# Feed-forward down-projection: nine Winograd block pairs instead of eight, earlier splitting of the fy operands, new tile tags for split operands, and a two-bank order for the output projection

A Trainium2 kernel in Tile, reviewed for correctness before it was run.

## The reference

~~~python
import math
import jax, jax.numpy as jnp
from jax import lax
import numpy as np
D_MODEL = 1024
BATCH = 1
SEQ = 512
DEPTH = 1
CHUNK = 64
H_A = 8
D_A = 64
H_I = 4
D_I = 64
TOPK_MAX = 256
SPARSE_Q_BLOCK = 32
H_B = 4
D_B = 64
DENSE_Q_BLOCK = 128
D_FF = ((8 * D_MODEL + 3 * 256 - 1) // (3 * 256)) * 256
RMS_EPS = 1e-6
MASK_VALUE = -1e30
W_QA = H_A * D_A
W_KA = H_A * D_A
W_VA = H_A * D_A
W_QB = H_B * 2 * D_B
W_KB = H_B * 2 * D_B
W_VB = H_B * 2 * D_B
W_QI = H_I * D_I
W_KI = D_I
W_WI = H_I
W_G = 2 * D_MODEL
_WIDTHS = [W_QA, W_KA, W_VA, W_QB, W_KB, W_VB, W_QI, W_KI, W_WI, W_G]
SPLITS = [int(v) for v in np.cumsum(_WIDTHS)[:-1]]
W_IN = int(sum(_WIDTHS))
kernel_name = 'hybrid_dsa_diffattn_gated_block'
def rms_norm(x, g):
    xf = x.astype(jnp.float32)
    y = xf * lax.rsqrt(jnp.mean(xf * xf, axis=-1, keepdims=True) + RMS_EPS)
    return (y * g.astype(jnp.float32)).astype(x.dtype)
def alibi_slopes(n):
    return jnp.asarray(2.0 ** (-8.0 * np.arange(1, n + 1) / n), dtype=jnp.float32)
def dsa_sparse_attention(q, k, v, q_idx, k_idx, w_idx):
    B, S = q.shape[0], q.shape[1]
    n_sel = min(TOPK_MAX, S // 4)
    nblk = S // SPARSE_Q_BLOCK
    slopes = alibi_slopes(H_A)
    key_chunk = jnp.arange(S) // CHUNK
    kif = k_idx.astype(jnp.float32)
    def to_blocks(a):
        return a.reshape((B, nblk, SPARSE_Q_BLOCK) + a.shape[2:]).swapaxes(0, 1)
    def block(args):
        i, qb, qib, wb = args
        t = i * SPARSE_Q_BLOCK + jnp.arange(SPARSE_Q_BLOCK)
        t_chunk = t // CHUNK
        admissible = key_chunk[None, :] <= t_chunk[:, None]
        logits = jnp.einsum('bqhd,bsd->bqhs', qib.astype(jnp.float32), kif)
        idx_score = jnp.einsum('bqh,bqhs->bqs', wb.astype(jnp.float32), jax.nn.relu(logits))
        idx_score = jnp.where(admissible[None], idx_score, -jnp.inf)
        _, sel = lax.top_k(idx_score, n_sel)
        valid = (sel // CHUNK) <= t_chunk[None, :, None]
        k_sel = jax.vmap(lambda kk, ii: kk[ii])(k, sel)
        v_sel = jax.vmap(lambda vv, ii: vv[ii])(v, sel)
        s = jnp.einsum('bqhd,bqkhd->bhqk', qb.astype(jnp.float32),
                       k_sel.astype(jnp.float32)) * (D_A ** -0.5)
        dist = jnp.abs(t[None, :, None] - sel).astype(jnp.float32)
        s = s - slopes[None, :, None, None] * dist[:, None]
        s = jnp.where(valid[:, None], s, MASK_VALUE)
        p = jax.nn.softmax(s, axis=-1)
        o = jnp.einsum('bhqk,bqkhd->bqhd', p, v_sel.astype(jnp.float32))
        return o.astype(q.dtype)
    out = lax.map(block, (jnp.arange(nblk), to_blocks(q), to_blocks(q_idx), to_blocks(w_idx)))
    return out.swapaxes(0, 1).reshape(B, S, H_A * D_A)
def differential_attention(q, k, v, lam, subln_g, lambda_init):
    B, S = q.shape[0], q.shape[1]
    nblk = S // DENSE_Q_BLOCK
    slopes = alibi_slopes(H_B)
    key_pos = jnp.arange(S)
    key_chunk = key_pos // CHUNK
    kf = k.astype(jnp.float32)
    vf = v.astype(jnp.float32)
    def block(args):
        i, qb = args
        t = i * DENSE_Q_BLOCK + jnp.arange(DENSE_Q_BLOCK)
        s = jnp.einsum('bqhmd,bshmd->bhmqs', qb.astype(jnp.float32), kf) * (D_B ** -0.5)
        dist = jnp.abs(t[:, None] - key_pos[None, :]).astype(jnp.float32)
        bias = -slopes[:, None, None, None] * dist[None, None]
        allowed = key_chunk[None, :] <= (t // CHUNK)[:, None]
        s = jnp.where(allowed, s + bias, MASK_VALUE)
        p = jax.nn.softmax(s, axis=-1)
        a = p[:, :, 0] - lam * p[:, :, 1]
        o = jnp.einsum('bhqs,bshe->bqhe', a, vf)
        o = rms_norm(o, subln_g) * (1.0 - lambda_init)
        return o.astype(q.dtype)
    qblk = q.reshape((B, nblk, DENSE_Q_BLOCK) + q.shape[2:]).swapaxes(0, 1)
    out = lax.map(block, (jnp.arange(nblk), qblk))
    return out.swapaxes(0, 1).reshape(B, S, H_B * 2 * D_B)
def setup_inputs(seed: int = 0) -> dict:
    key = jax.random.key(seed)
    ks = jax.random.split(key, 24)
    f32 = jnp.float32
    def w(k, shape, fan_in, gain=1.0):
        return jax.random.normal(k, shape, f32) * (gain * fan_in ** -0.5)
    def g(k, n):
        return 1.0 + 0.02 * jax.random.normal(k, (DEPTH, n), f32)
    return {
        'x': jax.random.normal(ks[0], (BATCH, SEQ, D_MODEL), f32),
        'c': jax.random.normal(ks[1], (BATCH, D_MODEL), f32),
        'w_ada': w(ks[2], (DEPTH, D_MODEL, 6 * D_MODEL), D_MODEL, 0.5),
        'b_ada': 0.02 * jax.random.normal(ks[3], (DEPTH, 6 * D_MODEL), f32),
        'norm1_g': g(ks[4], D_MODEL),
        'w_in': w(ks[5], (DEPTH, D_MODEL, W_IN), D_MODEL),
        'qn_a': g(ks[6], D_A),
        'kn_a': g(ks[7], D_A),
        'qn_b': g(ks[8], D_B),
        'kn_b': g(ks[9], D_B),
        'lam_q1': 0.1 * jax.random.normal(ks[10], (DEPTH, D_B), f32),
        'lam_k1': 0.1 * jax.random.normal(ks[11], (DEPTH, D_B), f32),
        'lam_q2': 0.1 * jax.random.normal(ks[12], (DEPTH, D_B), f32),
        'lam_k2': 0.1 * jax.random.normal(ks[13], (DEPTH, D_B), f32),
        'subln_g': g(ks[14], 2 * D_B),
        'w_up_a': w(ks[15], (DEPTH, H_A * D_A, D_MODEL), H_A * D_A),
        'w_up_b': w(ks[16], (DEPTH, H_B * 2 * D_B, D_MODEL), H_B * 2 * D_B),
        'w_o': w(ks[17], (DEPTH, D_MODEL, D_MODEL), D_MODEL),
        'norm2_g': g(ks[18], D_MODEL),
        'w_ff1': w(ks[19], (DEPTH, D_MODEL, D_FF), D_MODEL),
        'w_ff3': w(ks[20], (DEPTH, D_MODEL, D_FF), D_MODEL),
        'w_ff2': w(ks[21], (DEPTH, D_FF, D_MODEL), D_FF),
    }
def reference(x, c, w_ada, b_ada, norm1_g, w_in, qn_a, kn_a, qn_b, kn_b,
              lam_q1, lam_k1, lam_q2, lam_k2, subln_g, w_up_a, w_up_b, w_o,
              norm2_g, w_ff1, w_ff3, w_ff2):
    B, S = x.shape[0], x.shape[1]
    cs = jax.nn.silu(c)
    for l in range(DEPTH):
        lambda_init = 0.8 - 0.6 * math.exp(-0.3 * l)
        mod = cs @ w_ada[l] + b_ada[l]
        shift1, scale1, gate1, shift2, scale2, gate2 = jnp.split(mod, 6, axis=-1)
        h = rms_norm(x, norm1_g[l]) * (1.0 + scale1[:, None]) + shift1[:, None]
        proj = h @ w_in[l]
        qa, ka, va, qb, kb, vb, qi, ki, wi, gates = jnp.split(proj, SPLITS, axis=-1)
        qa = rms_norm(qa.reshape(B, S, H_A, D_A), qn_a[l])
        ka = rms_norm(ka.reshape(B, S, H_A, D_A), kn_a[l])
        va = va.reshape(B, S, H_A, D_A)
        y_a = dsa_sparse_attention(qa, ka, va, qi.reshape(B, S, H_I, D_I), ki, wi)
        qb = rms_norm(qb.reshape(B, S, H_B, 2, D_B), qn_b[l])
        kb = rms_norm(kb.reshape(B, S, H_B, 2, D_B), kn_b[l])
        vb = vb.reshape(B, S, H_B, 2 * D_B)
        lam = (jnp.exp(jnp.sum(lam_q1[l].astype(jnp.float32) * lam_k1[l].astype(jnp.float32)))
               - jnp.exp(jnp.sum(lam_q2[l].astype(jnp.float32) * lam_k2[l].astype(jnp.float32)))
               + lambda_init)
        y_b = differential_attention(qb, kb, vb, lam, subln_g[l], lambda_init)
        g_a, g_b = jnp.split(jax.nn.sigmoid(gates), 2, axis=-1)
        merged = g_a * (y_a @ w_up_a[l]) + g_b * (y_b @ w_up_b[l])
        x = x + gate1[:, None] * (merged @ w_o[l])
        h2 = rms_norm(x, norm2_g[l]) * (1.0 + scale2[:, None]) + shift2[:, None]
        ff = (jax.nn.silu(h2 @ w_ff1[l]) * (h2 @ w_ff3[l])) @ w_ff2[l]
        x = x + gate2[:, None] * ff
    return x
_drawn_inputs = setup_inputs
def setup_inputs(seed=0):
    import zlib
    import numpy as np
    out = dict(_drawn_inputs(seed))
    spreads = {}
    factors = {'norm1_g': 4.969,
     'qn_a': 8.0,
     'kn_a': 8.0,
     'qn_b': 8.0,
     'kn_b': 8.0,
     'lam_q1': 200.0,
     'lam_k1': 2.677,
     'lam_q2': 47.8,
     'lam_k2': 8.863,
     'subln_g': 24.622,
     'norm2_g': 8.0}
    for name, (base, spread) in spreads.items():
        noise = np.random.default_rng([zlib.crc32(name.encode()), seed]).standard_normal(out[name].shape)
        drawn = base * np.exp(spread * noise) if base else spread * noise
        out[name] = __import__('jax').numpy.asarray(drawn.astype(out[name].dtype))
    for name, factor in factors.items():
        out[name] = (out[name] * factor).astype(out[name].dtype)
    return out
~~~

## The kernel before

This version passed the check below.

Parts that the change does not touch are left out, as marked.

~~~python
import heapq
from contextlib import ExitStack, contextmanager
import numpy as np
import concourse.bass as bass
import concourse.tile as tile
from concourse import bass_isa, mybir
from concourse._compat import with_exitstack
F32 = mybir.dt.float32
BF16 = mybir.dt.bfloat16
F32R = mybir.dt.float32r
AF = mybir.ActivationFunctionType
ALU = mybir.AluOpType
AX = mybir.AxisListType
P = 128
S = 512
D = 1024
DFF = 2816
NB = 4
EPS = 1e-6
LAMBDA_INIT = 0.2
MASKED = -3.0e38
TAKEN = -3.4e38
BIG = 1.0e30
A_SLOPE = [2.0 ** -(h + 1) for h in range(8)]
B_SLOPE = [2.0 ** -(2 * (h + 1)) for h in range(4)]
C_T, C_SC, N_CST = 0, 512, 520
V_BS, V_BH, V_G1, V_BS2, V_BH2, V_G2, V_QA, V_KA, V_QB, V_KB, V_SUB, V_CC, V_EYE = 0, 8, 16, 24, 32, 40, 48, 49, 50, 51, 52, 53, 61
N_VEC = 61 + P
QUADS = ["qb0", "kb0", "vb0", "qb1", "kb1", "vb1", "qa0", "ka0", "va0", "qa1", "ka1", "va1"]
QCOL = {"qa": 0, "ka": 512, "va": 1024, "qb": 1536, "kb": 2048, "vb": 2560}
PROG = """scores s8 g0 qb1 vb0 B1 vb1 B0 g3 qa0 g13 g12 kb1 ka0 s9 s8 s9 B2 va0 s99 s8 qa1 g10 B3 g8 ka1 A2 A0 A3 va1
A1 l2 A4 A6 l2 g2 g9 g5 A5 l2 A7 u0 g1 l2 u1 k1 g11 k1 g14 k1 g7 k1 g15 k1 u2 k1 u3 k1 g4 k1 g6 u4 u5 u6 u7 l99 k99"""
PROG = PROG.split()
NP, FD = 8, 1
def _units():
    u = [("p", k) for k in range(8)]
    for w in PROG:
        if w in QUADS:
            u += [(w, 0), (w, 1)]
        elif w[0] == "g":
            u.append(("g", int(w[1:])))
        elif w[0] == "u":
            u.append(("up", int(w[1:])))
    u += [("o", k, h) for h in range(2) for k in range(4)]
    for j in range(22):
        u += [("f1", j), ("f3", j)]
    for k in range(NP):
        u += [("fe", k), ("fo", k)]
    for k in range(NP):
        u += [("go", k), ("gt", k)]
    u += [("f2", j) for j in range(2 * NP, 22)]
    return u
UNITS = _units()
UIX = {u: i for i, u in enumerate(UNITS)}
def _consts():
    c = np.zeros((P, N_CST), np.float32)
    p = np.arange(P)[:, None]
    u = np.arange(S)[None, :]
    t = np.abs(p + 384 - u).astype(np.float32)
    t[0:64, 448:512] = BIG
    c[:, C_T:C_T + S] = t
    for j in range(4):
        c[0:64, C_SC + j] = -0.125 / A_SLOPE[2 * j]
        c[64:128, C_SC + j] = -0.125 / A_SLOPE[2 * j + 1]
        c[:, C_SC + 4 + j] = -0.125 / B_SLOPE[j]
    return c
def _pack(inp):
    f = {k: np.asarray(v) for k, v in inp.items()}
    w_in = f["w_in"][0]
    def stat(w):
        k = w.shape[0] // P
        return w.reshape(k, P, w.shape[1]).transpose(1, 0, 2).reshape(P, -1)
    wun = np.zeros((len(UNITS), P, 1024), np.float32)
    for i, u in enumerate(UNITS):
        if u[0] == "p":
            w = w_in[128 * u[1]:128 * u[1] + 128]
            w = np.concatenate([w[:, 3072:3396], w[:, 1536:1792], w[:, 2048:2304]], axis=1)
        elif u[0] in QUADS:
            c = QCOL[u[0][:2]] + 256 * int(u[0][2])
            w = stat(w_in[512 * u[1]:512 * u[1] + 512, c:c + 256])
        elif u[0] == "g":
            c = 3396 + 128 * u[1]
            w = stat(w_in[:, c:c + 128])
        elif u[0] == "up":
            c = slice(128 * u[1], 128 * u[1] + 128)
            w = np.concatenate([stat(f["w_up_a"][0][:, c]), stat(f["w_up_b"][0][:, c])], axis=1)
        elif u[0] == "o":
            w = stat(f["w_o"][0][256 * u[1]:256 * u[1] + 256, 512 * u[2]:512 * u[2] + 512])
        elif u[0] == "f1":
            w = stat(f["w_ff1"][0][:, 128 * u[1]:128 * u[1] + 128])
        elif u[0] == "f3":
            w = stat(f["w_ff3"][0][:, 128 * u[1]:128 * u[1] + 128])
        elif u[0] in ("fe", "fo", "go"):
            j = 2 * u[1] + (u[0] != "fe")
            w = f["w_ff2"][0][128 * j:128 * j + 128, :]
        elif u[0] == "gt":
            w = f["w_ff2"][0][256 * u[1]:256 * u[1] + 128, 512:]
        elif u[0] == "f2":
            w = f["w_ff2"][0][128 * u[1]:128 * u[1] + 128, :]
        wun[i, :, :w.shape[1]] = w
    wa = f["w_ada"][0]
    sec = [wa[:, 1024 * i:1024 * i + 1024] for i in range(6)]
    ba = f["b_ada"][0].reshape(6, 1024)
    def tcol(i):
        return sec[i].T.reshape(8, P, 1024)
    adat = np.stack([np.stack([tcol(1), tcol(0)], axis=1), np.stack([tcol(4), tcol(3)], axis=1)])
    adar = np.stack([sec[2].reshape(8, P, 1024), sec[5].reshape(8, P, 1024)])
    vec = np.zeros((P, N_VEC), np.float32)
    def col(v):
        return v.reshape(8, P).T
    vec[:, V_BS:V_BS + 8] = col(ba[1])
    vec[:, V_BH:V_BH + 8] = col(ba[0])
    vec[:, V_G1:V_G1 + 8] = col(f["norm1_g"][0])
    vec[:, V_BS2:V_BS2 + 8] = col(ba[4])
    vec[:, V_BH2:V_BH2 + 8] = col(ba[3])
    vec[:, V_G2:V_G2 + 8] = col(f["norm2_g"][0])
    for c, n in ((V_QA, "qn_a"), (V_KA, "kn_a"), (V_QB, "qn_b"), (V_KB, "kn_b")):
        vec[:, c] = np.tile(f[n][0], 2)
    vec[:, V_SUB] = f["subln_g"][0]
# ... lines 120 to 132 left out
W_MOVE, L_MOVE, S_MOVE = 250, -200, -100
ON_DVE = ('f1', 'f3', 'f2', 'p', 'o', 'up') + tuple(('g', j) for j in (14, 7, 15, 4, 6))
NRAW, NW, NT = 4, 3, 36
DMA_LAG = 2000.0
PE_SLACK = 300.0
FS = 2
DUP_POOL = ('kb0', 'kb1', 'ka0')
HA = 4, 4, 4, 1
XS = (0, 1, 2)
ADA_TAG = "pt"
PC, XE, IB, H_MOVE, GT = 4, 4, 8, 40, 1
LA = 2
NS, NSX, NPT = 4, 6, 4
AI = (0, 1, 2, 3)
BI = (0, 1, 2, 3)
# ... lines 148 to 171 left out
class Buf(Ref):
# ... lines 173 to 177 left out
    def real(self):
        if self.tile is None:
            self.tile = self.pool.tile(self.shape, F32, name=self.name, tag=self.tag)
# ... lines 181 to 189 left out
class Order:
    HOP, FREE = 70.0, 200.0
    HOPS = {("PE", "PE"): 0, ("PE", "ACT"): 197, ("PE", "DVE"): 196, ("ACT", "ACT"): 153, ("ACT", "DVE"): 131, ("ACT", "PE"): 230,
            ("ACT", "POOL"): 159, ("DVE", "DVE"): 127, ("DVE", "ACT"): 128, ("DVE", "PE"): 256, ("DVE", "POOL"): 155,
            ("POOL", "DVE"): 60, ("POOL", "POOL"): 100, ("POOL", "PE"): 200, ("POOL", "ACT"): 100}
    BANKS = "mm", "sb", "tb"
    FIFO = ("raw", "whi", "wlo", "h", "m", "sx", "pt", "sb")
    def __init__(self):
        self.ops, self.shift = [], 0
    def op(self, eng, cost, fn, r=(), w=(), lat=0.0, also=(), after=(), table=None, port=False):
# ... lines 200 to 217 left out
        for x in w:
            if x.key is None:
                x.v.writes, x.v.reads = {None: [o]}, {}
            else:
                for k in x.key if isinstance(x.key, frozenset) else (x.key,):
                    x.v.writes[k] = [o]
                    x.v.reads.pop(k, None)
        deps.discard(o)
        o.need = len(deps)
# ... lines 227 to 240 left out
    def plan(self, slots):
# ... lines 242 to 244 left out
        for o in self.ops:
            for b in o.bufs:
                if b.tag in line and id(b) not in seen:
                    seen.add(id(b))
                    line[b.tag].append((o.prio, id(b)))
# ... lines 250 to 260 left out
        while heap:
            now = heap[0][0]
            while heap and heap[0][0] <= now:
                _, _, what, o = heapq.heappop(heap)
                if what == "ready":
                    heapq.heappush(ready[o.eng], (o.prio, len(out), id(o), o))
                elif what == "done":
                    for b in o.bufs:
                        b.left -= 1
                        if b.left == 0 and b.tag in free:
                            free[b.tag] += 1
            for e in engs:
# ... lines 273 to 276 left out
                while ready[e]:
                    x = heapq.heappop(ready[e])
                    new = {}
                    for b in x[3].bufs:
                        if id(b) not in taken and b.tag in free:
                            new[b.tag] = new.get(b.tag, 0) + 1
                    late = any(b.tag in line and id(b) not in taken and line[b.tag][-1] != id(b) for b in x[3].bufs)
                    if late or (e == "DVE" and x[3].port and port > now):
                        held.append(x)
                        continue
# ... lines 287 to 296 left out
                for b in pick.bufs:
                    if id(b) not in taken:
# ... lines 299 to 301 left out
                        if b.tag in line:
                            line[b.tag].pop()
                at[e] = now + pick.cost
                if pick.port:
                    if port > now:
                        at[e] += port - now
                    port = at[e]
                if pick.table is not None and pick.table != table:
                    table = pick.table
                    at[e] += 1290.0
# ... lines 312 to 315 left out
                n += 1
                heapq.heappush(heap, (pick.end + (self.HOP if e == "DMA" else self.FREE), n, "done", pick))
                n += 1
                for d in pick.then:
                    x = pick.end + self.HOPS.get((e, d.eng), self.HOP)
                    if d.eng == "PE" and e in ("ACT", "DVE", "POOL"):
                        x += PE_SLACK
                    if x > d.ready:
# ... lines 324 to 336 left out
def _body(ctx: ExitStack, tc: tile.TileContext, a, out):
    nc = tc.nc
    G = Order()
    pools, slots = {}, {}
    def pool(tag, shape, bufs, space=None):
        kw = {} if space is None else {"space": space}
        pools[tag] = (ctx.enter_context(tc.tile_pool(name="p" + tag, bufs=bufs, **kw)), shape)
# ... lines 344 to 347 left out
    def pair(tag, name):
        if tag in ("m", "pt"):
            b = new(tag, name)
            return b[:, 0:512].k(0), b[:, 512:1024].k(1)
        return new(tag, name), new(tag, name)
    cpool = ctx.enter_context(tc.tile_pool(name="const", bufs=1))
# ... lines 354 to 361 left out
    pool("s", [P, 512], NS)
    pool("sx", [P, 512], NSX)
    pool("pt", [P, 1024], NPT)
    pool("sm", [P, 16], 24)
    pool("mm", [P, 512], 4, bass.MemoryType.PSUM)
    pool("sb", [P, 512], 2, bass.MemoryType.PSUM)
    pool("tb", [P, 512], 2, bass.MemoryType.PSUM)
# ... lines 369 to 373 left out
    def act(o, i, n, f=AF.Copy, bias=None, scale=1.0, accum=None, also=(), after=()):
        def fn():
            if f == AF.Copy and bias is None and not isinstance(scale, Ref) and scale == 1.0:
                nc.scalar.copy(g(o), g(i))
            elif f == AF.Copy and bias is None:
                nc.scalar.mul(g(o), g(i), g(scale))
            else:
# ... lines 381 to 386 left out
        table = f if f in (AF.Exp, AF.Sigmoid, AF.Silu) else None
        k, psum = len(refs(bias, scale, accum)), isinstance(i.v, Bank)
        op = G.op("ACT", (52 if psum else 94) + 0.833 * n + 93 * k, fn, refs(i, bias, scale), refs(o, accum), also=also,
                  after=exps if f == AF.Sigmoid else after, table=table)
# ... lines 391 to 393 left out
    def dve(n, fast, fn, r, w, k=0, two=()):
        G.op("DVE", 69 + (0.52 if fast else 1.04) * n + 61 * k, fn, refs(*r), refs(*w),
             port=bool(two) and not any(isinstance(x.v, Bank) for x in two))
    def sub(o, i, j, n):
        dve(n, False, lambda: nc.vector.tensor_sub(g(o), g(i), g(j)), (i, j), (o,), two=(i, j))
# ... lines 399 to 433 left out
    def dma(o, src, kb, q="SP"):
        eng = {"SP": nc.sync, "ACT": nc.scalar, "POOL": nc.gpsimd}[q]
        G.op("DMA", max(300, kb * 2.55), lambda: eng.dma_start(g(o), src), (), (o,), lat=DMA_LAG)
    class Bank(Buf):
        def __init__(self, name, tag="mm"):
            super().__init__(pools[tag][0], tag, pools[tag][1], name)
            self.count = 0
        def mm(self, ap, lhsT, rhs, n):
            i = self.count
            self.count += 1
            G.op("PE", max(107, 13.4 + n / 2.4),
                 lambda: nc.tensor.matmul(g(ap), g(lhsT.r()), g(rhs.r()), start=i == 0, stop=i == self.count - 1), refs(lhsT, rhs), (ap,))
        def three(self, ap, wh, wl, mh, ml, n):
            self.mm(ap, wh, mh, n)
            self.mm(ap, wh, ml, n)
            self.mm(ap, wl, mh, n)
        def two(self, ap, q, qs, k, kl, ks, n):
            self.mm(ap, q[:, qs], k[:, ks], n)
            self.mm(ap, q[:, qs], kl[:, ks], n)
        def tr(self, ap, in_, idt):
            G.op("PE", 109, lambda: nc.tensor.transpose(g(ap), g(in_), g(idt)), refs(in_, idt), (ap,))
# ... lines 455 to 475 left out
    def split(u):
# ... lines 477 to 480 left out
        if u[0] == "fo":
            e, o = raws.pop(("fe", u[1]))[0], raws.pop(u)[0]
            (e0, e1), (o0, o1) = ([x[:, 512 * h:512 * h + 512].k(h) for h in range(2)] for x in (e, o))
            sub(e1, e1, e0, 512)
# ... lines 485 to 492 left out
        if u[0] == "gt":
            o, t = raws.pop(("go", u[1]))[0], raws.pop(u)[0][:, 0:512]
            sub(t, o[:, 512:1024], t, 512)
            for v, x, n in ((("go", u[1]), o, 1024), (u, t, 512)):
# ... lines 497 to 500 left out
            return
        t, n = raws.pop(u)
        if u[0] == "f2" and u[1] >= 19:
            hi, lo = ([new("t", "f2") for _ in range(2)] for _ in range(2))
            for h in range(2):
# ... lines 506 to 510 left out
        if u[0] == "p":
            lo = new("wlo", "wlo")
            for x, c, m in ((n, slice(324, 836), 512), (t, slice(0, 324), 324)):
                cp(hi[:, c].k(m), x, m)
                (sb if "p" in ON_DVE else psub)(lo[:, c].k(m), x, hi[:, c].k(m), m)
# ... lines 516 to 528 left out
    def take(u):
        ahead(UIX[u] + 1 + (LA if u[0] != "p" or u[1] > 6 else 0))
        return splits.pop(u)
    crow = new("raw", "crow")
    dma(crow[0:1, :], a["c"], 4)
# ... lines 534 to 541 left out
    for h in range(2):
        b = Bank("cs", "tb")
        G.op("PE", 860, lambda b=b, h=h: nc.tensor.matmul(g(b), g(ones[0:1, :]), g(crow[0:1, 512 * h:512 * h + 512]), start=True, stop=True),
             (ones, crow), (b,))
# ... lines 546 to 579 left out
    def hs_(x, k, n0=0, n1=512):
        if k == 0:
            w = 512 // PC
            return x[:, k, n0:n1].k(frozenset((0, p) for p in range(PC) if n0 < p * w + w and n1 > p * w))
        return x[:, k, n0:n1].k(k)
    def make_h(cb):
        b, f = Bank("xT", "tb"), new("t", "xT")
        pieces = PC if cb == 0 else 1
        n = 512 // pieces
        for p in range(pieces):
            for t in range(p * NB // pieces, (p + 1) * NB // pieces):
                b.tr(b[:, t * P:(t + 1) * P].k(p), xs[t][:, cb * P:(cb + 1) * P], ident)
            c = slice(p * n, p * n + n)
            act(f[:, c].k(p), b[:, c].k(p), n, AF.Identity, bias=one(hcol, cb), scale=one(acol, cb))
            h, l = (x[:, cb, c].k((0, p) if cb == 0 else cb) for x in (hh, hl))
# ... lines 595 to 597 left out
    def stat_mm(bank, w, k, c=None, m=128, n0=0, n1=512, key=None):
        c = k * P if c is None else c
        ws = slice(c, c + m)
        bank.three(bank[:m, 0:n1 - n0], w[0][:, ws].k(key), w[1][:, ws].k(key), hs_(hh, k, n0, n1), hs_(hl, k, n0, n1), n1 - n0)
    def quad_mm(banks, w, k, t, w0=None, key=None):
        bank = banks[t // 2]
        c = (t % 2) * 256
        w0 = (k % 4) * 256 if w0 is None else w0
        ws = slice(w0, w0 + 256)
        n0 = t * P
        bank.three(bank[:, c:c + 256], hs_(hh, k, n0, n0 + P), hs_(hl, k, n0, n0 + P), w[0][:, ws].k(key), w[1][:, ws].k(key), 256)
    gk, gtmp, sub8 = const(8, "gk"), const(2, "gtmp"), const(1, "sub8")
    def make_gains():
# ... lines 611 to 616 left out
    HALF = slice(0, 64), slice(64, 128)
# ... lines 618 to 628 left out
    def quad_out(name, banks):
# ... lines 630 to 662 left out
        for pr in range(2):
            b = Bank("qkT", "tb")
            for t in range(NB):
                c = (t % 2) * 256 + pr * P
# ... lines 667 to 689 left out
    def quad(name):
        banks = [Bank(name), Bank(name)]
        for k2 in range(2):
            w = take((name, k2))
# ... lines 694 to 705 left out
    for cb in range(8):
# ... lines 707 to 718 left out
        if cb == 0:
            bi = [Bank("idx", x) for x in ("sb", "sb", "tb")]
            bq, bk = [Bank("qb0"), Bank("qb0")], [Bank("kb0"), Bank("kb0")]
            idle = Bank("idle", "tb")
            with G.moved(60):
                for _ in range(13):
# ... lines 725 to 745 left out
    for j in range(2):
        for e in range(2):
            x, s = HALF[e], slice(384 * e, 384 * e + 384)
            cp(qit[j][x, s].k((0, e)), bi[j][x, 0:384], 384)
        for e in range(2):
            x, y, s = HALF[e], HALF[1 - e], slice(384 * e, 384 * e + 384)
            sb(qit[j][y, s].k((1, e)), bi[j][x, 0:384], qit[j][x, s].k((0, e)), 384)
    wit = new("s", "wit")
    act(wit[64:68, :], bi[2][64:68, :], 512)
    bw = Bank("wi", "tb")
    for i in range(1, NB):
        bw.tr(bw[:, 4 * i:4 * i + 4], wit[64:68, i * P:(i + 1) * P], ident[64:68, 64:68])
    wi = const(16, "wi")
    act(wi[:, 4:16], bw[:, 4:16], 12)
    make_lam()
    m1, m2 = new("m", "sc"), new("m", "sc")
    sc = [None, m1[:, 0:256].k(1), m1[:, 256:640].k(2), m2[:, 0:512]]
    dist = [toep[:, 384:512]] + sc[1:]
    def scores(i):
        n = P * (i + 1)
        for h in range(4):
            b = Bank("score", "sb")
            e = h % 2
            c = 384 * e + (i - 1) * P
            q, qs = qit[h // 2], slice(c, c + P)
            b.mm(b[:, :n], q[:, qs].k(frozenset(((0, e), (1, e)))), kih[:, 0:n].k(frozenset(((0, 0), (0, 1)))), n)
            b.mm(b[:, :n], q[:, qs].k(frozenset(((0, e), (1, e)))), kil[:, 0:n], n)
            r = b
            act(r[:, :n], b[:, :n], n, AF.Relu)
# ... lines 775 to 791 left out
    def att_exp(q, k, e, i, d, slope, sums):
        n = P * (i + 1)
        b = Bank("S", "sb")
        qs = slice(i * P, (i + 1) * P)
        b.two(b[:, :n], q[e], qs, k[e], k[2 + e], slice(0, n), n)
        s, nm = new("sx", "sx"), new("sm", "nm")[:, 0:1]
        ttr(s[:, :n], b[:, :n], d, slope, 3.0e38, ALU.add, ALU.min, nm, n)
        act(s[:, :n], s[:, :n], n, AF.Exp, bias=nm, scale=-1.0, accum=sums)
# ... lines 800 to 808 left out
    def transposed(ps):
        his, los = [], []
        for bn, n in ((0, 512), (1, 512), (2, 256)):
            b = Bank("PT", "tb")
            for i in range(NB):
                for kb in range(i + 1):
                    pb, c = place(kb, i)
                    if pb == bn:
                        b.tr(b[:, c:c + P], ps[i][:, kb * P:(kb + 1) * P], ident)
            h, l = pair("pt", "pt")
            cp(h[:, :n], b[:, :n], n)
            sb(l[:, :n], b[:, :n], h[:, :n], n)
# ... lines 821 to 824 left out
    def head_b(h):
# ... lines 826 to 843 left out
        his, los = transposed(ps)
        ot = Bank("PVb", "tb")
        for kb in range(NB):
            bn, c = place(kb, kb)
            w = S - kb * P
            vh, vl = v[kb // 2]
            vs = slice((kb % 2) * 256 + pr * P, (kb % 2) * 256 + pr * P + P)
            ot.three(ot[:, kb * P:512], vh[:, vs], vl[:, vs], his[bn][:, c:c + w], los[bn][:, c:c + w], w)
        os = new("s", "os")
        ts(os, ot, 2.0 ** 66, ALU.min, 512, -2.0 ** 66, ALU.max, fast=False)
        o = Bank("oT", "tb")
        for i in range(NB):
            o.tr(o[:, i * P:(i + 1) * P], os[:, i * P:(i + 1) * P], ident)
# ... lines 857 to 864 left out
        mul(yn.rearrange("p (a b) -> p a b", b=P), o.rearrange("p (a b) -> p a b", b=P), r0.spread([P, 4, P], 2), 512)
        b = Bank("yT", "tb")
        for t in range(NB):
            b.tr(b[:, t * P:(t + 1) * P], yn[:, t * P:(t + 1) * P], ident)
# ... lines 869 to 873 left out
    def head_a(h):
        n, pr = h // 4, (h % 4) // 2
        q, k, v = store[f"qa{n}"][pr], store[f"ka{n}"][pr], store[f"va{n}"]
        rows = slice(64 * (h % 2), 64 * (h % 2) + 64)
        sums, ra = new("sm", "asum"), new("sm", "ara")
        ps = [att_exp(q, k, h % 2, i, dist[i], A_SLOPE[h], sums[:, i:i + 1].k(i)) for i in range(NB)]
# ... lines 880 to 886 left out
        his, los = transposed(ps)
        o = Bank("PVa", "tb")
        for pt in (his, los):
            for kb in range(NB):
                bn, c = place(kb, kb)
                w = S - kb * P
                o.mm(o[:, kb * P:512], v[kb][:, h % 4, :], pt[bn][:, c:c + w], w)
        low = new("s", "ylow")
        act(low[0:64, :], o[64:128, :], 512)
# ... lines 896 to 904 left out
    def gate(j):
        w = take(("g", j))
        b = Bank("gate", "tb" if j == 0 and GT else "mm")
        for k in range(8):
            stat_mm(b, w, k)
        gate_out(j, b)
    merged = {}
    def up(m):
        wh, wl = take(("up", m))
        bs = []
        for i, br in enumerate("ab"):
            b = Bank("up")
            for k in range(4):
                yh, yl = yt[br, k]
                c = slice((4 * i + k) * P, (4 * i + k + 1) * P)
                b.three(b, wh[:, c], wl[:, c], yh, yl, 512)
            bs.append(b)
        for i in range(2):
# ... lines 923 to 926 left out
        add(ga, ga, gb, 512)
        h, l = new("t", "mh"), new("t", "ml")
        cp(h, ga, 512)
        sb(l, ga, h, 512)
        merged[m] = (h, l)
    accs = {}
    def ada_row(s, k):
        if k == 0:
            acc = new("m", "acc")
            accs[s] = acc
            G.op("POOL", 1200, lambda: nc.gpsimd.memset(g(acc), 0.0), (), (acc,))
            dma(acc[0:1, :], a["brow"][s:s + 1, :], 4)
        acc = accs[s]
        w = new("raw", "raw")
        dma(w, a["adar"][s][k], 512)
        stt(acc, w, csc[:, k:k + 1], acc, ALU.mult, ALU.add, 1024)
        if k == 7:
            gb = new("m", "gbc")
            h, l = new("whi", "acch"), new("wlo", "accl")
            cp(h, acc, 1024)
            sb(l, acc, h, 1024)
            for e in range(2):
                c = slice(512 * e, 512 * e + 512)
                b = Bank("acc", "tb")
                b.mm(b, ones, h[:, c], 512)
                b.mm(b, ones, l[:, c], 512)
                act(gb[:, c].k(e), b, 512)
            accs[s] = gb
    rounds = [(i, r) for i in range(1, NB) for r in range(17)]
    def select(n):
        for _ in range(n):
            if rounds:
                i, r = rounds.pop(0)
                with G.moved(S_MOVE):
                    if r < 16:
                        select_round(i)
                    else:
                        select_end(i)
    late, late2 = [("r", 0, k) for k in range(8)], [("c", 1, cb) for cb in range(8)]
    last = [("r", 1, k) for k in range(8)]
    def ada_late(n):
        for _ in range(n):
            if late:
                k, s, j = late.pop(0)
                with G.moved(L_MOVE):
                    if k == "c":
                        ada_col(1, j)
                    else:
                        ada_row(s, j)
    def ada_cols(n):
        for _ in range(n):
            if late2:
                with G.moved(L_MOVE):
                    ada_col(1, late2.pop(0)[2])
    ohl = {}
    onum = [0]
    def split_o(u):
        load(u)
        t, _ = raws.pop(u)
        _, k, h = u
        if u in (("o", 0, 0), ("o", 1, 0)):
            raws[u] = (t, 1024)
            split(u)
            hi, lo = splits.pop(u)
            for kk in range(2):
                ohl[2 * k + kk, h] = (hi[:, kk * 512:kk * 512 + 512], lo[:, kk * 512:kk * 512 + 512])
            return
        for kk in range(2):
            i = onum[0]
            onum[0] += 1
            tag = "pt" if i < 4 else ("sx" if i < 7 else "t")
            hi, lo = pair(tag, "wo")
            cp(hi, t[:, kk * 512:kk * 512 + 512], 512)
            (sb if "o" in ON_DVE else psub)(lo, t[:, kk * 512:kk * 512 + 512], hi, 512)
            ohl[2 * k + kk, h] = (hi, lo)
    for w in PROG:
        if w in QUADS:
            quad(w)
        elif w == "scores":
            for i in range(1, NB):
                scores(i)
        else:
            {"s": select, "A": head_a, "B": head_b, "g": gate, "u": up, "l": ada_late, "k": ada_cols}[w[0]](int(w[1:]))
    ahead(UIX[("o", 3, 1)] + 1)
    h2h, h2l = new("h", "h2h"), new("h", "h2l")
    x2 = {}
    for t in range(NB):
        xr = new("m", "xr")
        dma(xr, a["x"][t * P:(t + 1) * P, :], 512)
        ss, s1 = new("sm", "x2s"), new("sm", "x2q")
        for h in range(2):
            b = Bank("wo", "mm")
            for k in range(8):
                mh, ml = merged[k]
                ts_ = slice(t * P, (t + 1) * P)
                oh, ol = ohl[k, h]
                b.three(b, mh[:, ts_], ml[:, ts_], oh, ol, 512)
            xn = new("t", "x2")
            hs = slice(512 * h, 512 * h + 512)
            mul(xn, b, accs[0][:, hs], 512)
            add(xn, xn, xr[:, hs].k(h), 512)
            x2[t, h] = xn
            act(xr[:, hs].k(h), xn, 512, AF.Square, accum=ss[:, h:h + 1].k(h))
        add(s1[:, 0:1], ss[:, 0:1], ss[:, 1:2], 1)
        r = rstd(s1[:, 0:1], 1024, 1)
        xm = new("m", "xm")
        def part(x, h):
            return x[:, 512 * h:512 * h + 512].k(frozenset((h, c) for c in range(4)))
        for h in range(2):
            ts(part(xm, h), x2[t, h], r, ALU.mult, 512)
        for h in range(2):
            b = Bank("h2T", "tb")
            for c in range(4):
                cb = 4 * h + c
                b.tr(b[:, c * P:(c + 1) * P], xm[:, cb * P:(cb + 1) * P].k((h, c)), ident)
            for c in range(4):
                cb = 4 * h + c
                o, i = xm[:, cb * P:(cb + 1) * P].k((h, c)), b[:, c * P:(c + 1) * P]
                if c < HA[t]:
                    act(o, i, P, AF.Identity, bias=one(hcol, 8 + cb), scale=one(acol, 8 + cb))
                else:
                    ts(o, i, one(acol, 8 + cb), ALU.mult, P, one(hcol, 8 + cb), ALU.add, fast=False)
            src = part(xm, h).rearrange("p (c x) -> p c x", c=4)
            dh = h2h[:, 4 * h:4 * h + 4, t * P:(t + 1) * P].k((t, h))
            dl = h2l[:, 4 * h:4 * h + 4, t * P:(t + 1) * P].k((t, h))
            cp(dh, src, 512)
            sb(dl, src, dh, 512)
    fs = {}
    fz = [new("t", "fz") for _ in range(NP)]
    fy = [new("t", "fy") for _ in range(NP)]
    fn = [new("t", "fn") for _ in range(NP)]
    fm = [new("t", "fm") for _ in range((NP + 1) // 2)]
    early = [("pt", "m"), ("m", "m"), ("t", "t")]
    ftags = ["sx"] * (NSX // 2) + ["pt"] * (NPT - 1)
    fa = {}
    def form(k):
        f11, f22 = (fz[k][:, 256 * h:256 * h + 256].k(h) for h in range(2))
        f12, f21 = (fy[k][:, 256 * h:256 * h + 256].k(h) for h in range(2))
        s1, s2 = (fn[k][:, 256 * h:256 * h + 256].k(h) for h in range(2))
        c = 256 * (k % 2)
        add(s1, f21, f22, 256)
        sub(s2, s1, f11, 256)
        sub(f21, f11, f21, 256)
        sub(fm[k // 2][:, c:c + 256].k(k % 2), f12, s2, 256)
    def parts(x, h, l, after=()):
        act(h.r(), x, 512, after=after)
        sb(l, x, h, 512)
        return h, l
    def split_first(k, his, los):
        fa[k] = [parts(x, h, l) for x, h, l in zip((fz[k], fn[k]), his, los)]
    late = last
    ffw, ffb = {}, {}
    def ff_mm(j, n0, n1):
        if j not in ffw:
            ffw[j] = take(("f1", j)), take(("f3", j))
            ffb[j] = Bank("ff1"), Bank("ff3")
        for b, w in zip(ffb[j], ffw[j]):
            for k in range(8):
                ks = slice(k * P, (k + 1) * P)
                hk = [x[:, k, n0:n1] for x in (h2h, h2l)]
                if n1 < 512:
                    hk = [x.k(frozenset((t, k // 4) for t in range(n1 // P))) for x in hk]
                b.three(b[:, n0:n1], w[0][:, ks], w[1][:, ks], hk[0], hk[1], n1 - n0)
    for j in range(FS):
        ff_mm(j, 0, 256)
    for j in range(22):
        if j >= 6:
            ada_late(1)
        ff_mm(j, 256 if j < FS else 0, 512)
        b1, b3 = ffb[j]
        s = new("s", "silu")
        act(s, b1, 512, AF.Silu)
        k = j // 2
        if k >= NP:
            mul(s, b3, s, 512)
            h, l = pair(ftags[j - 2 * NP], "f")
            cp(h, s, 512)
            sb(l, s, h, 512)
            fs[j] = (h, l)
            continue
        for h in range(2):
            z = (fz if h == j % 2 else fy)[k]
            c = slice(256 * h, 256 * h + 256)
            mul(z[:, c].k(h), b3[:, c], s[:, c], 256)
        if j % 2:
            form(k)
            if k < len(early):
                split_first(k, *(pair(x, "fh") for x in early[k]))
    more = [x[:, i, :].k(i) for x in (new("h", "fh"), new("h", "fh")) for i in range(8)]
    pa, pc = [Bank("ff2a") for _ in range(2)], [Bank("ff2c") for _ in range(2)]
    pb, pd = [Bank("ff2b", "sb") for _ in range(2)], [Bank("ff2d", "tb") for _ in range(2)]
    def prods(banks, hl_, c0, w, n0):
        hi, lo = hl_
        for i, b in enumerate(banks):
            c = slice(c0 + i * P, c0 + i * P + P)
            b.three(b, hi[:, c], lo[:, c], w[0][:, n0:n0 + 512], w[1][:, n0:n0 + 512], 512)
    for k in range(NP):
        we, wo_ = take(("fe", k)), take(("fo", k))
        if len(early) <= k + FD < NP:
            split_first(k + FD, (more.pop(0), more.pop(0)), (new("t", "fl"), new("t", "fl")))
        z, n = fa[k]
        todo = [(pa, z, 0, we, 0), (pc, n, 0, we, 512), (pb, n, 256, wo_, 512), (pd, z, 256, wo_, 0)]
        if k == NP - 1:
            todo[1:3] = todo[2:0:-1]
        for x in todo:
            prods(*x)
    ue, uv, uw = [], [], []
    for i in range(2):
        e, v, w = new("t", "ue"), new("t", "uv"), new("t", "uw")
        done = act(e, pa[i], 512)
        add(v, pb[i], e, 512)
        add(w, pc[i], v, 512)
        add(v, pd[i], v, 512)
        ue.append(e)
        uv.append(v)
        uw.append(w)
    pg, pe, pf = [Bank("ff2g") for _ in range(2)], [Bank("ff2e") for _ in range(2)], [Bank("ff2f", "sb") for _ in range(2)]
    for k in range(NP):
        y = parts(fy[k], more.pop(0) if more else new("t", "fh"), new("t", "fl"), (done,))
        if k % 2 == 0:
            m = parts(fm[k // 2], new("t", "fh"), new("t", "fl"), (done,))
        wo_, wt = take(("go", k)), take(("gt", k))
        prods(pg, y, 0, wo_, 0)
        prods(pe, m, 256 * (k % 2), wo_, 512)
        prods(pf, y, 256, wt, 0)
    ob = {}
    def rest_of(u, t, h):
        mul(u, u, accs[1][:, 512 * h:512 * h + 512], 512)
        add(x2[t, h], u, x2[t, h], 512)
    for i in range(2):
        x = new("t", "ux")
        add(x, pf[i], uw[i], 512)
        add(uv[i], pf[i], uv[i], 512)
        ob[i, 0], ob[i, 1], ob[2 + i, 0], ob[2 + i, 1] = pg[i], pe[i], Bank("ff2", "tb"), Bank("ff2", "sb")
        for u, t, h in ((ue[i], i, 0), (uw[i], i, 1), (uv[i], 2 + i, 0), (x, 2 + i, 1)):
            rest_of(u, t, h)
    NK = 2 * NP
    ws = {}
    for j in range(NK, 22):
        ws[j] = [x if isinstance(x, list) else (x[:, 0:512], x[:, 512:1024]) for x in take(("f2", j))]
    for t in range(NB):
        for h in range(2):
            ts_ = slice(t * P, (t + 1) * P)
            b = ob[t, h]
            halves = ((0, 256), (256, 512)) if (t, h) == (NB - 1, 1) else ((0, 512),)
            for n0, n1 in halves:
                n, c = n1 - n0, slice(n0, n1)
                gs, rest = accs[1][:, 512 * h + n0:512 * h + n1], x2[t, h][:, c]
                if n0:
                    b, c = Bank("ff2"), slice(0, n)
                for j in range(NK, 22):
                    b.three(b[:, c], fs[j][0][:, ts_], fs[j][1][:, ts_], *(x[h][:, n0:n1] for x in ws[j]), n)
                o = new("s", "out")[:, 0:n]
                mul(o, b[:, c], gs, n)
                add(o, o, rest, n)
                q = nc.sync if h == 0 or n0 else nc.scalar
                G.op("DMA", max(460, 1.44 * n),
                     lambda o=o, q=q, t=t, d0=512 * h + n0, n=n: q.dma_start(out[t * P:(t + 1) * P, d0:d0 + n], g(o)), (o,), (), lat=2000.0)
    with tc.manual_schedule():
        G.issue(slots)
def kernel(**inputs):
    import concourse.bacc as _bacc
    from concourse.bass_utils import run_bass_kernel_spmd as _run
    nc = _bacc.Bacc("TRN2", target_bir_lowering=False, num_devices=1)
    arrays = {f"in_{k}": v for k, v in _pack(inputs).items()}
    a = {k[3:]: nc.dram_tensor(k, v.shape, mybir.dt.from_np(v.dtype), kind="ExternalInput").ap() for k, v in arrays.items()}
    out = nc.dram_tensor("out_y", (S, D), F32, kind="ExternalOutput").ap()
    with tile.TileContext(nc) as tc:
        _body(tc, a, out)
    r = _run(nc, [arrays], core_ids=[0])
    return r.results[0]["out_y"].reshape(1, S, D)
~~~

## The change

The change moves one more pair of feed-forward row blocks from the plain product into the seven-product Winograd form by setting `NP` to 9, which leaves four plain blocks (j = 18 to 21). The third early split moves from `t` tiles to `pt` tiles, so that the larger set of `fz`, `fy`, `fn` and `fm` tiles still fits its pool. Spare slices of the two recycled `h` tiles split some `fy` operands during the first product phase, three steps behind, so fewer splits wait for `done`. For the first row block of the output projection, both halves run k = 0..6 before k = 7, so TensorE has work while `merged[7]` is finished.

~~~diff
--- before.py
+++ after.py
@@ -30,9 +30,9 @@
 QCOL = {"qa": 0, "ka": 512, "va": 1024, "qb": 1536, "kb": 2048, "vb": 2560}
 PROG = """scores s8 g0 qb1 vb0 B1 vb1 B0 g3 qa0 g13 g12 kb1 ka0 s9 s8 s9 B2 va0 s99 s8 qa1 g10 B3 g8 ka1 A2 A0 A3 va1
 A1 l2 A4 A6 l2 g2 g9 g5 A5 l2 A7 u0 g1 l2 u1 k1 g11 k1 g14 k1 g7 k1 g15 k1 u2 k1 u3 k1 g4 k1 g6 u4 u5 u6 u7 l99 k99"""
 PROG = PROG.split()
-NP, FD = 8, 1
+NP, FD, FY = 9, 1, 3
 def _units():
     u = [("p", k) for k in range(8)]
     for w in PROG:
         if w in QUADS:
@@ -1013,15 +1013,16 @@
     for t in range(NB):
         xr = new("m", "xr")
         dma(xr, a["x"][t * P:(t + 1) * P, :], 512)
         ss, s1 = new("sm", "x2s"), new("sm", "x2q")
+        bw = [Bank("wo", "mm") for _ in range(2)]
+        ts_ = slice(t * P, (t + 1) * P)
+        for k, h in [(k, h) for h in range(2) for k in range(8)] if t else [(k, h) for ks in (range(7), (7,)) for h in range(2) for k in ks]:
+            mh, ml = merged[k]
+            oh, ol = ohl[k, h]
+            bw[h].three(bw[h], mh[:, ts_], ml[:, ts_], oh, ol, 512)
         for h in range(2):
-            b = Bank("wo", "mm")
-            for k in range(8):
-                mh, ml = merged[k]
-                ts_ = slice(t * P, (t + 1) * P)
-                oh, ol = ohl[k, h]
-                b.three(b, mh[:, ts_], ml[:, ts_], oh, ol, 512)
+            b = bw[h]
             xn = new("t", "x2")
             hs = slice(512 * h, 512 * h + 512)
             mul(xn, b, accs[0][:, hs], 512)
             add(xn, xn, xr[:, hs].k(h), 512)
@@ -1055,11 +1056,11 @@
     fz = [new("t", "fz") for _ in range(NP)]
     fy = [new("t", "fy") for _ in range(NP)]
     fn = [new("t", "fn") for _ in range(NP)]
     fm = [new("t", "fm") for _ in range((NP + 1) // 2)]
-    early = [("pt", "m"), ("m", "m"), ("t", "t")]
-    ftags = ["sx"] * (NSX // 2) + ["pt"] * (NPT - 1)
-    fa = {}
+    early = [("pt", "m"), ("m", "m"), ("pt", "pt")]
+    ftags = ["sx"] * (NSX // 2) + ["pt"]
+    fa, fb = {}, {}
     def form(k):
         f11, f22 = (fz[k][:, 256 * h:256 * h + 256].k(h) for h in range(2))
         f12, f21 = (fy[k][:, 256 * h:256 * h + 256].k(h) for h in range(2))
         s1, s2 = (fn[k][:, 256 * h:256 * h + 256].k(h) for h in range(2))
@@ -1123,8 +1124,10 @@
     for k in range(NP):
         we, wo_ = take(("fe", k)), take(("fo", k))
         if len(early) <= k + FD < NP:
             split_first(k + FD, (more.pop(0), more.pop(0)), (new("t", "fl"), new("t", "fl")))
+        if k >= FY and more:
+            fb[k - FY] = parts(fy[k - FY], more.pop(0), new("t", "fl"))
         z, n = fa[k]
         todo = [(pa, z, 0, we, 0), (pc, n, 0, we, 512), (pb, n, 256, wo_, 512), (pd, z, 256, wo_, 0)]
         if k == NP - 1:
             todo[1:3] = todo[2:0:-1]
@@ -1141,9 +1144,9 @@
         uv.append(v)
         uw.append(w)
     pg, pe, pf = [Bank("ff2g") for _ in range(2)], [Bank("ff2e") for _ in range(2)], [Bank("ff2f", "sb") for _ in range(2)]
     for k in range(NP):
-        y = parts(fy[k], more.pop(0) if more else new("t", "fh"), new("t", "fl"), (done,))
+        y = fb[k] if k in fb else parts(fy[k], new("t", "fh"), new("t", "fl"), (done,))
         if k % 2 == 0:
             m = parts(fm[k // 2], new("t", "fh"), new("t", "fl"), (done,))
         wo_, wt = take(("go", k)), take(("gt", k))
         prods(pg, y, 0, wo_, 0)
~~~

## The check

The check is the build for the chip, then a run in the instruction-level simulator with its race detector on. The run must end, and the outputs must be finite and agree with the reference within bounds. The ways it can end:

A. it passes
B. a data race: two accesses to the same memory (SBUF, PSUM or DRAM) that nothing orders, a PSUM bank conflict among them
C. a semaphore race: a wait that different increments can meet, or an increment or clear that is not ordered with a wait and can change what the wait sees
D. deadlock or hang: instructions wait on each other for ever, whether the build finds the cycle, the simulator stops, or the run times out
E. NaN or inf turns up in an output or on the way
F. wrong values: finite, but they differ from the reference by more than the check allows
G. a read of memory that was never written or still holds another tile's data, or an access out of bounds
H. the build refuses the kernel: no space, an operand or instruction that the hardware rules do not allow, or a check of the builder such as low-precision accumulation
I. the chip stops the program with an error

## The review, before the run

**Output projection.** Each row block now holds two `mm` banks, `bw[0]` and `bw[1]`. Both orderings visit every (k, h) once, so each bank gets 24 matmuls, with `start` on its first and `stop` on its last. The interleaved groups lie in different banks, so one group's start cannot clear the other's written-bits. Two row blocks fill the four `mm` banks, and row block 2 waits for the `mul` that drains row block 0. `ff_mm(j, 0, 256)` needs h2h of row blocks 0 and 1, so their banks are free by then and row block 3 goes first by priority. Safe.

**Units and packing.** `fe`, `fo`, `go` and `gt` run over k = 0..8, so j reaches 17. `f2` covers 18..21. `_units` and `_pack` both follow `NP`. Only `f2` 18 now uses `whi`/`wlo`; 19..21 still use `t`. Safe.

**pt and sx.** `early` takes one `pt` at k = 0 and two at k = 2, and `ftags[3]` takes one, which makes 4 = `NPT`. `ftags` has four entries for j = 18..21. Three `sx` pairs make 6 = `NSX`. Safe.

**more.** There are 16 slices. `split_first` takes two at each of k = 2..7, which is 12. The fb line takes one at each of k = 3..6, which is 4. At k = 7 `split_first` takes the last two, and `and more` then stops fb. `fb` holds 0..3 and the rest go through `parts`. No pop hits an empty list.

**t slots (36).** After the first stage there are 8 `x2` tiles plus 9+9+9+5 = 32, less 6 freed by the early splits, which gives 34. A later `split_first` needs two more for a moment, which gives 36. At `done` the count is 8 `x2`, 5 `fy`, 4 fb lows, 5 `fm` and 6 ue/uv/uw, which is 28. Ten more splits add one net each, so they do not all fit at once. The products of k = 0 and 1 return slots once `m` 0 is split, so a deadlock is unlikely, though the margin is smaller than before.

**fm, the place that deserves the least trust.** `fm` has `(NP + 1) // 2` = 5 tiles of 512 columns, and two values of k share one tile. `form` writes `fm[k // 2][:, c:c + 256].k(k % 2)` with `c = 256 * (k % 2)`. With NP = 8 every tile received both halves. With NP = 9, `fm[4]` is written only by k = 8, with c = 0, so only columns 0..255 are written. There is no k = 9 to write columns 256..511, and no memset covers them.

In the third stage, at k = 8, `if k % 2 == 0: m = parts(fm[k // 2], ...)` passes the whole tile. `parts` runs `act(h.r(), x, 512, after=after)` and then `sb(l, x, h, 512)`. Both read all 512 columns of `fm[4]`, so half of each read covers bytes this tile never wrote.

The `t` slots have been reused many times by then (`xT`, `mh`/`ml`, `wo`), so these bytes still belong to an earlier tile. The simulator refuses such a read. The scheduler's dependencies do not help, because an ordering edge does not supply a missing write.

The numbers would not suffer. `prods(pe, m, 256 * (k % 2), ...)` uses only columns 0..255 at k = 8, so the stale half never reaches PSUM. A comparison of outputs alone would miss the fault; the check on the read itself stops the run. Splitting only 256 columns for the last k, or clearing the unused half, would close it.

**Numerics.** One more Winograd pair adds slightly more cancellation. The hi/lo splits are unchanged.

Chances: A 9%, B 1%, C 1%, D 6%, E 4%, F 2%, G 74%, H 2%, I 1%.
Forecast: G

## The result

The version read memory that it had not written, or went out of bounds.

~~~text
RuntimeError: Attempt to read data for sbuf tensor fm_6424 (id: 983) accessed memory that's potentially conflicting with
  - fn_5382 (line 180, id: 843)
~~~

## The repair

A later version passed the same check. Against the failing version:

~~~diff
--- before.py
+++ after.py
@@ -1063,21 +1063,22 @@
     def form(k):
         f11, f22 = (fz[k][:, 256 * h:256 * h + 256].k(h) for h in range(2))
         f12, f21 = (fy[k][:, 256 * h:256 * h + 256].k(h) for h in range(2))
         s1, s2 = (fn[k][:, 256 * h:256 * h + 256].k(h) for h in range(2))
         c = 256 * (k % 2)
         add(s1, f21, f22, 256)
         sub(s2, s1, f11, 256)
         sub(f21, f11, f21, 256)
         sub(fm[k // 2][:, c:c + 256].k(k % 2), f12, s2, 256)
-    def parts(x, h, l, after=()):
-        act(h.r(), x, 512, after=after)
-        sb(l, x, h, 512)
+    def parts(x, h, l, after=(), n=512):
+        x, h, l = x[:, 0:n], h[:, 0:n], l[:, 0:n]
+        act(h.r(), x, n, after=after)
+        sb(l, x, h, n)
         return h, l
     def split_first(k, his, los):
         fa[k] = [parts(x, h, l) for x, h, l in zip((fz[k], fn[k]), his, los)]
     late = last
     ffw, ffb = {}, {}
     def ff_mm(j, n0, n1):
         if j not in ffw:
             ffw[j] = take(("f1", j)), take(("f3", j))
             ffb[j] = Bank("ff1"), Bank("ff3")
@@ -1141,19 +1142,19 @@
         add(w, pc[i], v, 512)
         add(v, pd[i], v, 512)
         ue.append(e)
         uv.append(v)
         uw.append(w)
     pg, pe, pf = [Bank("ff2g") for _ in range(2)], [Bank("ff2e") for _ in range(2)], [Bank("ff2f", "sb") for _ in range(2)]
     for k in range(NP):
         y = fb[k] if k in fb else parts(fy[k], new("t", "fh"), new("t", "fl"), (done,))
         if k % 2 == 0:
-            m = parts(fm[k // 2], new("t", "fh"), new("t", "fl"), (done,))
+            m = parts(fm[k // 2], new("t", "fh"), new("t", "fl"), (done,), min(512, 256 * (NP - k)))
         wo_, wt = take(("go", k)), take(("gt", k))
         prods(pg, y, 0, wo_, 0)
         prods(pe, m, 256 * (k % 2), wo_, 512)
         prods(pf, y, 256, wt, 0)
     ob = {}
     def rest_of(u, t, h):
         mul(u, u, accs[1][:, 512 * h:512 * h + 512], 512)
         add(x2[t, h], u, x2[t, h], 512)
     for i in range(2):
~~~

## Which parts matter

Each of these was run through the same check:

- only the part of the repair at lines 1072 to 1074 (from `def parts(x, h, l, after=()):`) of the failing version: read memory that it had not written, or went out of bounds, as before

## Why

**The fault.** The change sets `NP, FD, FY = 9, 1, 3`, and nine is odd. The `fm` tiles are shared by two block pairs each: `fm = [new("t", "fm") for _ in range((NP + 1) // 2)]` makes (9 + 1) // 2 = 5 of them.

The only writer of `fm` shown is in `form`: `sub(fm[k // 2][:, c:c + 256].k(k % 2), f12, s2, 256)`, with `c = 256 * (k % 2)`. For k = 0..7 the pairs (0,1), (2,3), (4,5), (6,7) fill both halves of `fm[0]`..`fm[3]`. For k = 8 the write goes to `fm[4]`, columns 0..255. There is no k = 9, so columns 256..511 of `fm[4]` are never written. With the old `NP` of 8 there were four tiles, each filled twice.

**How the message comes about.** In the last product loop, k = 8 is even, so `m = parts(fm[k // 2], new("t", "fh"), new("t", "fl"), (done,))` takes the whole of `fm[4]`. Inside `parts`, `act(h.r(), x, 512, after=after)` reads 512 columns, and `sb(l, x, h, 512)` reads them again. The second read needs `h`, which the first produces, so the `act` is the first to touch the unwritten half.

`fm` and `fn` tiles share the tag `t` and therefore its slots. An `fn` tile is read for the last time by `split_first`, after which its slot can go to a later tile. The tool says that reading `fm_6424` touched memory "potentially conflicting with" `fn_5382`. The unwritten half of the `fm` tile thus still belonged to an `fn` tile. "line 180" fits the `self.pool.tile(...)` call in `Buf.real`, through which tiles are made, so it does not locate the read.

**What the repair does.** `parts` gains a width `n=512` and cuts `x`, `h` and `l` to `0:n`. The call for `fm` passes `min(512, 256 * (NP - k))`. That is 512 at k = 0, 2, 4, 6 (from 2304, 1792, 1280, 768) and 256 at k = 8. The last split then reads exactly the columns that `form(8)` wrote. The consumer `prods(pe, m, 256 * (k % 2), wo_, 512)` starts at column 0 for k = 8 and takes two blocks of 128, so 256 columns are enough.

This is a cure, since the read of unwritten bytes is gone and nothing is filled in to hide it.

**Which lines count.** The new `parts` alone failed as before, as it must: no caller passes `n`, so every split still covers 512 columns. The call site is what changes the behaviour. By itself it would hand a fifth argument to a four-argument function (not run). The two parts work only together.

The new order in the output projection, `early`, `ftags` and the `fb` splits have nothing to do with the fault. The repair leaves them alone, and the repaired version passes with them and with `NP` at 9.

**Not settled.** The message gives no list index, so that `fm_6424` is `fm[4]` rests on the arithmetic. Which `fn` tile held the slot before is not shown. Clearing columns 256..511 of `fm[4]` instead would probably also pass (not run).

## On a chip

By the code, only the checker objects: the stale half would be copied into columns 256..511 of the split tiles, and at k = 8 `prods(pe, m, 256 * (k % 2), wo_, 512)` uses columns 0..255 only. The cost would be 256 wasted columns in one ScalarE and one VectorE operation. No chip run is shown.

## The review in hindsight

The review was right. The deciding step was to count writers per tile after the new `NP`: "`fm[4]` is written only by k = 8, with c = 0, so only columns 0..255 are written", and then to set this against the 512 columns that `parts` reads. It also kept two questions apart, whether the stale half reaches the output (it does not) and whether the read is allowed (it is not), and so chose G over F.

One detail it left open. It named `xT`, `mh`/`ml` and `wo` as earlier users of the `t` slots, which they are, but did not say which tile held these bytes last; the tool named an `fn` tile. Its own slot count, "less 6 freed by the early splits", already had `fn` tiles returning slots.

Its worry about the 36 `t` slots did not come true: the repair leaves those allocations alone, and that version passed.

## What to carry to other kernels

When a loop count becomes odd and two trips share one tile, count which part of the last tile is really written, and compare that with the width of every read of it. Rounding the number of tiles up, as `(NP + 1) // 2` does, allocates the last tile but does not fill it. A half that no later product uses can still be refused by the simulator if a copy reads it. Giving a helper a width argument changes nothing until the call that needs the narrower width passes it, as the run of that part alone showed.
